# A change to a kernel

A Trainium2 kernel in Tile. Each change is traced through the code before it is run; then its result is given, and at the end why.

## The inputs

From the reference program:

~~~python
D_MODEL = 1024
BATCH = 1
SEQ = 512
DEPTH = 2
CHUNK = 64
D_MIX = D_MODEL
A_WIDTH = D_MIX // 4
A_HEADS = 4
A_HEAD_DIM = A_WIDTH // A_HEADS
A_BLOCK = 128
POOL_WINDOWS = (2, 4, 8, 16)
B_WIDTH = D_MIX // 4
B_GROUP_DIM = B_WIDTH // len(POOL_WINDOWS)
C_WIDTH = D_MIX - A_WIDTH - B_WIDTH
C_HEADS = 8
C_HEAD_DIM = C_WIDTH // C_HEADS
ROPE_BASE = 10000.0
IN_COLS = 2 * A_WIDTH + B_WIDTH + 4 * C_WIDTH
D_FF = ((8 * D_MODEL // 3 + 127) // 128) * 128
CONV_WIDTH = 3
EPS = 1e-6
kernel_name = "hybrid_gmlp_pool_retention_convffn"
_drawn_inputs = setup_inputs
def setup_inputs(seed: int = 0) -> dict:
    key = jax.random.key(seed)
    ks = jax.random.split(key, 20)
    f32 = jnp.float32
    nrm = lambda k, shape, s: jax.random.normal(k, shape, f32) * s
    return {
        "x": jax.random.normal(ks[0], (BATCH, SEQ, D_MODEL), f32),
        "norm1_g": 1.0 + nrm(ks[1], (DEPTH, D_MODEL), 0.05),
        "w_in": nrm(ks[2], (DEPTH, D_MODEL, IN_COLS), D_MODEL ** -0.5),
        "a_vnorm_g": 1.0 + nrm(ks[3], (DEPTH, A_WIDTH), 0.05),
        "a_ws": nrm(ks[4], (DEPTH, A_HEADS, A_BLOCK, A_BLOCK), 0.5 * A_BLOCK ** -0.5),
        "a_bs": 1.0 + nrm(ks[5], (DEPTH, A_HEADS, A_BLOCK), 0.1),
        "b_w": nrm(ks[6], (DEPTH, len(POOL_WINDOWS), B_GROUP_DIM, B_GROUP_DIM), B_GROUP_DIM ** -0.5),
        "b_scale": 1.0 + nrm(ks[7], (DEPTH, B_WIDTH), 0.1),
        "c_norm_g": 1.0 + nrm(ks[8], (DEPTH, C_WIDTH), 0.05),
        "w_out": nrm(ks[9], (DEPTH, D_MIX, D_MODEL), D_MIX ** -0.5),
        "norm2_g": 1.0 + nrm(ks[10], (DEPTH, D_MODEL), 0.05),
        "w_up": nrm(ks[11], (DEPTH, D_MODEL, 2 * D_FF), D_MODEL ** -0.5),
        "conv_w": nrm(ks[12], (DEPTH, CONV_WIDTH, 2 * D_FF), CONV_WIDTH ** -0.5),
        "conv_b": nrm(ks[13], (DEPTH, 2 * D_FF), 0.02),
        "w_down": nrm(ks[14], (DEPTH, D_FF, D_MODEL), D_FF ** -0.5),
        "final_g": 1.0 + nrm(ks[15], (D_MODEL,), 0.05),
    }
def setup_inputs(seed=0):
    import zlib
    import numpy as np
    out = dict(_drawn_inputs(seed))
    spreads = {}
    factors = {'a_vnorm_g': 6.905, 'conv_b': 3.031, 'c_norm_g': 2.773}
    for name, (base, spread) in spreads.items():
        noise = np.random.default_rng([zlib.crc32(name.encode()), seed]).standard_normal(out[name].shape)
        drawn = base * np.exp(spread * noise) if base else spread * noise
        out[name] = __import__('jax').numpy.asarray(drawn.astype(out[name].dtype))
    for name, factor in factors.items():
        out[name] = (out[name] * factor).astype(out[name].dtype)
    return out
~~~

## The kernel

This version passes the check below.

~~~python
from contextlib import ExitStack
import numpy as np
import concourse.bass as bass
import concourse.tile as tile
from concourse import mybir
from concourse._compat import with_exitstack
from concourse.masks import make_identity
F32 = mybir.dt.float32
F32R = mybir.dt.float32r
AF = mybir.ActivationFunctionType
ALU = mybir.AluOpType
AX = mybir.AxisListType
P = 128
D = 1024
T = 512
DEPTH = 2
KT = D // P
NT = T // P
AW = 256
CW = 512
HEADS = 8
DH = 64
CHUNK = 64
DFF = 2816
FT = DFF // P
NHALF = 2
FH = FT // NHALF
WINS = (2, 4, 8, 16)
EPS = 1e-6
C_N1, C_N2, C_VG, C_BS, C_CG, C_CW, C_CB = 0, 8, 16, 18, 20, 24, 24 + 3 * 2 * FT
LC = C_CB + 2 * FT
C_FG = DEPTH * LC
NV = C_FG + KT
SLOTS_PER_LAYER = 96
LOOK = 3
class Weights:
    def __init__(self, tc, ctx, wflat):
        self.nc = tc.nc
        self.w = wflat
        self.raw_pool = ctx.enter_context(tc.tile_pool(name="wraw", bufs=3))
        self.hi_pool = ctx.enter_context(tc.tile_pool(name="whi", bufs=LOOK + 2))
        self.lo_pool = ctx.enter_context(tc.tile_pool(name="wlo", bufs=LOOK + 2))
        self.n = DEPTH * SLOTS_PER_LAYER
        self.next = 0
        self.slots = {}
        self.raw = None
    def first(self, load_x):
        nc = self.nc
        for s in range(4):
            if s % 2 == 0:
                raw = self.raw_pool.tile([P, 2, 2, T], F32, tag="raw", name=f"wr{s}")
            hi = self.hi_pool.tile([P, 2, T], F32R, tag="hi", name=f"wh{s}")
            lo = self.lo_pool.tile([P, 2, T], F32R, tag="lo", name=f"wl{s}")
            for i in range(2):
                r = raw[:, s % 2, i]
                c = (s % 2) * 2 + i
                nc.sync.dma_start(out=r, in_=self.w[s // 2][:, c * T : (c + 1) * T])
                load_x(2 * s + i)
                nc.scalar.copy(hi[:, i], r)
                nc.vector.tensor_tensor(out=lo[:, i], in0=r, in1=hi[:, i].bitcast(F32), op=ALU.subtract)
            self.slots[s] = tuple(t.rearrange("p a (b c) -> p (a b) c", c=P) for t in (hi, lo))
        self.next = 4
    def _emit(self, s):
        nc = self.nc
        if s % 2 == 0:
            self.raw = self.raw_pool.tile([P, 2, KT, P], F32, tag="raw", name=f"wr{s}")
            nc.sync.dma_start(out=self.raw, in_=self.w[s // 2].rearrange("p (a k c) -> p a k c", a=2, k=KT))
        src = self.raw[:, s % 2]
        hi = self.hi_pool.tile([P, KT, P], F32R, tag="hi", name=f"wh{s}")
        lo = self.lo_pool.tile([P, KT, P], F32R, tag="lo", name=f"wl{s}")
        nc.scalar.copy(hi, src)
        nc.vector.tensor_tensor(out=lo, in0=src, in1=hi.bitcast(F32), op=ALU.subtract)
        self.slots[s] = (hi, lo)
        self.slots.pop(s - LOOK - 2, None)
    def get(self, s):
        while self.next < min(self.n, s + LOOK + 1):
            self._emit(self.next)
            self.next += 1
        return self.slots[s]
@with_exitstack
def trunk(ctx: ExitStack, tc: tile.TileContext, xT, wflat, vec, ws_t, bias_t, bw, rope, dmask, cnt, sel, out):
    nc = tc.nc
    cp = ctx.enter_context(tc.tile_pool(name="const", bufs=1))
    lp = ctx.enter_context(tc.tile_pool(name="layer", bufs=1))
    up = ctx.enter_context(tc.tile_pool(name="units", bufs=48))
    pp = ctx.enter_context(tc.tile_pool(name="padded", bufs=4))
    sp = ctx.enter_context(tc.tile_pool(name="small", bufs=4))
    qsp = ctx.enter_context(tc.tile_pool(name="qs", bufs=4))
    psp = ctx.enter_context(tc.tile_pool(name="ps", bufs=8, space=bass.MemoryType.PSUM))
    W = Weights(tc, ctx, wflat)
    def U(name, dt=F32, cols=T):
        return up.tile([P, cols], dt, tag="u", name=name)
    def PS(name):
        return psp.tile([P, T], F32, tag="ps", name=name)
    def f(ap):
        return ap.bitcast(F32)
    def split(src, name, cols=T):
        hi = U(name + "h", F32R, cols)
        lo = U(name + "l", F32R, cols)
        nc.scalar.copy(hi, src)
        nc.vector.tensor_tensor(out=lo, in0=src, in1=f(hi), op=ALU.subtract)
        return hi, lo
    X = []
    vecs = cp.tile([P, NV], F32, name="vecs")
    ident = cp.tile([P, P], F32, name="ident")
    make_identity(nc, ident)
    ones = cp.tile([P, 1], F32, name="ones")
    nc.vector.memset(ones, 1.0)
    eps = cp.tile([P, 1], F32, name="eps")
    nc.vector.memset(eps, EPS)
    selt = cp.tile([P, 2], F32, name="selt")
    nc.gpsimd.dma_start(out=selt, in_=sel)
    cntt = cp.tile([P, 2, 17], F32, name="cntt")
    nc.gpsimd.dma_start(out=cntt, in_=cnt)
    def rsqrt(src, n, scale, name):
        m = sp.tile([P, n], F32, tag="rm", name=name + "m")
        nc.vector.tensor_scalar(out=m, in0=src, scalar1=scale, scalar2=EPS, op0=ALU.mult, op1=ALU.add)
        r0 = sp.tile([P, n], F32, tag="r0", name=name + "a")
        nc.scalar.activation(out=r0, in_=src, func=AF.Sqrt, scale=scale, bias=eps)
        nc.vector.reciprocal(r0, r0)
        nc.vector.tensor_tensor(out=m, in0=m, in1=r0, op=ALU.mult)
        nc.vector.tensor_tensor(out=m, in0=m, in1=r0, op=ALU.mult)
        nc.vector.tensor_scalar(out=m, in0=m, scalar1=-0.5, scalar2=1.5, op0=ALU.mult, op1=ALU.add)
        r = sp.tile([P, n], F32, tag="rr", name=name + "r")
        nc.vector.tensor_tensor(out=r, in0=r0, in1=m, op=ALU.mult)
        return r
    class Norm:
        def __init__(self, name, col):
            self.name, self.col = name, col
            self.h, self.l = [], []
            self.s = None
        def feed(self, k, parts=True):
            n = f"{self.name}_{k}"
            if parts:
                g = vecs[:, self.col + k : self.col + k + 1]
                hi = U(n + "h", F32R)
                lo = U(n + "l", F32R)
                nc.scalar.activation(out=hi, in_=X[k], func=AF.Identity, scale=g)
                nc.vector.scalar_tensor_tensor(out=lo, in0=X[k], scalar=g, in1=f(hi), op0=ALU.mult, op1=ALU.subtract)
                self.h.append(hi)
                self.l.append(lo)
            sq = U(n + "q")
            nc.scalar.activation(out=sq, in_=X[k], func=AF.Square)
            if k == 0:
                self.s = sq
            elif k == KT - 1:
                self.last = sq
            else:
                nc.gpsimd.tensor_tensor(out=self.s, in0=self.s, in1=sq, op=ALU.add)
        def stats(self):
            n = self.name
            ss = PS(n + "ss")
            for b in range(NT):
                bs = slice(b * P, (b + 1) * P)
                nc.tensor.matmul(ss[:, b : b + 1], self.s[:, bs], ones, start=True, stop=False)
                nc.tensor.matmul(ss[:, b : b + 1], self.last[:, bs], ones, start=False, stop=True)
            self.tok = rsqrt(ss[:, :NT], NT, 1.0 / D, n)
        def spread(self, copy=True):
            n = self.name
            rb = PS(n + "rb")
            for b in range(NT):
                nc.tensor.matmul(
                    rb[:, b * P : (b + 1) * P],
                    self.tok[:, b : b + 1].to_broadcast([P, P]),
                    ident,
                    start=True,
                    stop=True,
                )
            self.bc = rb
            if copy:
                self.bc = U(n + "bc")
                nc.scalar.copy(self.bc, rb)
    def mm3(ps, wt, k, xh, xl, first, last):
        hi, lo = wt
        nc.tensor.matmul(ps, hi[:, k, :], xh, start=first, stop=False)
        nc.tensor.matmul(ps, hi[:, k, :], xl, start=False, stop=False)
        nc.tensor.matmul(ps, lo[:, k, :], xh, start=False, stop=last)
    def proj(name, s, hs, ls, order=range(KT)):
        wt = W.get(s)
        ps = PS(name)
        order = list(order)
        for i, k in enumerate(order):
            mm3(ps, wt, k, hs[k], ls[k], i == 0, i == KT - 1)
        return ps
    def token_proj(name, s0, nslots, ncols, hs, ls):
        per = D // ncols
        pack = T // ncols
        full = [PS(f"{name}{b}") for b in range(NT // pack)]
        banks = [full[b // pack][:, (b % pack) * ncols : (b % pack + 1) * ncols] for b in range(NT)]
        for i in range(nslots):
            hi, lo = W.get(s0 + i)
            hi = hi.rearrange("p k c -> p (k c)").rearrange("p (k c) -> p k c", c=ncols)
            lo = lo.rearrange("p k c -> p (k c)").rearrange("p (k c) -> p k c", c=ncols)
            for kk in range(per):
                k = i * per + kk
                for b in range(NT):
                    o = banks[b]
                    bs = slice(b * P, (b + 1) * P)
                    nc.tensor.matmul(o, hs[k][:, bs], hi[:, kk, :], start=k == 0 and b % pack == 0, stop=False)
                    nc.tensor.matmul(o, hs[k][:, bs], lo[:, kk, :], start=False, stop=False)
                    nc.tensor.matmul(o, ls[k][:, bs], hi[:, kk, :], start=False, stop=k == KT - 1 and b % pack == pack - 1)
        return banks
    def mixing(l, nm, nxt):
        base = l * SLOTS_PER_LAYER
        vc = l * LC
        hs, ls = nm.h, nm.l
        def col(c):
            return vecs[:, vc + c : vc + c + 1]
        wst = lp.tile([P, 4, P], F32, tag="wst", name=f"wst{l}")
        nc.gpsimd.dma_start(out=wst, in_=ws_t[l])
        nc.gpsimd.memset(wst[CHUNK:P, :, 0:CHUNK], 0.0)
        bit = lp.tile([P, 2, P], F32, tag="bit", name=f"bit{l}")
        nc.gpsimd.dma_start(out=bit, in_=bias_t[l])
        bwt = lp.tile([P, 2, P], F32, tag="bwt", name=f"bwt{l}")
        nc.gpsimd.dma_start(out=bwt, in_=bw[l])
        cosr, sinr = U(f"cos{l}"), U(f"sin{l}")
        nc.gpsimd.dma_start(out=cosr, in_=rope[0])
        nc.gpsimd.dma_start(out=sinr, in_=rope[1])
        vb = token_proj(f"v{l}_", base, 4, CW, hs, ls)
        nm.stats()
        V = []
        for b in range(NT):
            vf = U(f"vf{l}_{b}")
            nc.scalar.activation(out=vf, in_=vb[b], func=AF.Identity, scale=nm.tok[:, b : b + 1])
            mu = sp.tile([P, HEADS], F32, tag="mu", name=f"mu{l}_{b}")
            v3 = vf.rearrange("p (h e) -> p h e", h=HEADS)
            nc.vector.reduce_sum(mu, v3, axis=AX.X)
            nc.vector.tensor_scalar(out=mu, in0=mu, scalar1=1.0 / DH, scalar2=None, op0=ALU.mult)
            nc.vector.tensor_tensor(out=v3, in0=v3, in1=mu.unsqueeze(2).to_broadcast([P, HEADS, DH]), op=ALU.subtract)
            V.append(split(vf, f"V{l}_{b}"))
        def rotated(name, ps):
            t, w = U(name + "t"), U(name + "w")
            nc.vector.tensor_tensor(out=t, in0=ps, in1=cosr, op=ALU.mult)
            for i in range(4):
                j = i ^ 1
                nc.scalar.copy(w[32 * i : 32 * i + 32], ps[32 * j : 32 * j + 32])
            nc.vector.tensor_tensor(out=w, in0=w, in1=sinr, op=ALU.mult)
            nc.vector.tensor_tensor(out=t, in0=t, in1=w, op=ALU.add)
            return t
        halves = (slice(0, DH), slice(DH, P))
        QS = {}
        def q(p):
            ps = proj(f"q{l}_{p}", base + 4 + 2 * p, hs, ls)
            if p == 0:
                nm.spread()
                nc.vector.tensor_tensor(out=cosr, in0=cosr, in1=nm.bc, op=ALU.mult)
                nc.vector.tensor_tensor(out=sinr, in0=sinr, in1=nm.bc, op=ALU.mult)
            t = rotated(f"rq{l}_{p}", ps)
            qs = [qsp.tile([P, 2, T], F32R, tag="qs", name=f"qs{l}_{p}_{o}") for o in range(2)]
            for o in range(2):
                a, b = halves[o], halves[1 - o]
                nc.scalar.copy(qs[o][a, 0], t[a])
                nc.vector.tensor_tensor(out=qs[o][a, 1], in0=t[a], in1=f(qs[o])[a, 0], op=ALU.subtract)
                nc.sync.dma_start(out=f(qs[o])[b], in_=f(qs[o])[a])
            QS[p] = qs
        def k(p):
            qs = QS.pop(p)
            t = rotated(f"rk{l}_{p}", proj(f"k{l}_{p}", base + 5 + 2 * p, hs, ls))
            for o in range(2):
                a, b = halves[o], halves[1 - o]
                ks = U(f"ks{l}_{p}_{o}", F32R)
                nc.scalar.copy(ks[a], t[a])
                nc.vector.tensor_tensor(out=ks[b], in0=t[a], in1=f(ks)[a], op=ALU.subtract)
                stacks[2 * p + o] = qs[o], ks
        stacks = {}
        S = {}
        y_sb = {}
        yn = {}
        def scores(h):
            qs, ks = stacks.pop(h)
            d0, d1 = U(f"d0_{l}_{h}"), U(f"d1_{l}_{h}")
            nc.gpsimd.dma_start(out=d0, in_=dmask[h, :, :T])
            nc.gpsimd.dma_start(out=d1, in_=dmask[h, :, T:])
            res = []
            for i, blocks in enumerate((((0, 0, 512, 0),), ((1, 128, 384, 0),), ((2, 256, 256, 0), (3, 256, 256, 256)))):
                ps = PS(f"sc{l}_{h}_{i}")
                n = 0
                for j, t0, w, o in blocks:
                    js = slice(j * P, (j + 1) * P)
                    nc.tensor.matmul(ps[:, o : o + w], ks[:, js], qs[:, 0, t0 : t0 + w], start=True, stop=False)
                    nc.tensor.matmul(ps[:, o : o + w], ks[:, js], qs[:, 1, t0 : t0 + w], start=False, stop=True)
                    n = o + w
                sf = U(f"sf{l}_{h}_{i}", F32, n)
                nc.vector.tensor_tensor(out=sf, in0=ps[:, :n], in1=(d1 if i == 2 else d0)[:, :n], op=ALU.mult)
                res.append(split(sf, f"S{l}_{h}_{i}", n))
            S[h] = res
        def ymix(h):
            s = S.pop(h)
            ps = PS(f"y{l}_{h}")
            todo = ((0, 0, 0, 512, 0), (1, 1, 128, 384, 0), (2, 2, 256, 256, 0), (3, 2, 256, 256, 256))
            cs = slice(h * DH, (h + 1) * DH)
            for j, i, t0, w, o in todo:
                sh, sl = s[i]
                vh, vl = V[j]
                dst = ps[:DH, t0 : t0 + w]
                nc.tensor.matmul(dst, vh[:, cs], sh[:, o : o + w], start=j == 0, stop=False)
                nc.tensor.matmul(dst, vh[:, cs], sl[:, o : o + w], start=False, stop=False)
                nc.tensor.matmul(dst, vl[:, cs], sh[:, o : o + w], start=False, stop=j == 3)
            p, odd = divmod(h, 2)
            if not odd:
                y_sb[p] = U(f"ysb{l}_{p}")
            nc.scalar.copy(y_sb[p][odd * DH : odd * DH + DH], ps[:DH])
        yr = {}
        def yvar(p):
            sq = U(f"ysq{l}_{p}")
            nc.scalar.activation(out=sq, in_=y_sb[p], func=AF.Square)
            vps = PS(f"yv{l}_{p}")
            for b in range(NT):
                nc.tensor.matmul(vps[:, 2 * b : 2 * b + 2], sq[:, b * P : (b + 1) * P], selt, start=True, stop=True)
            yr[p] = rsqrt(vps[:, : 2 * NT], 2 * NT, 1.0 / DH, f"yr{l}_{p}")
        def ycat(p):
            r = yr.pop(p)
            rb = PS(f"yb{l}_{p}")
            for b in range(NT):
                for o in range(2):
                    nc.tensor.matmul(
                        rb[o * DH : o * DH + DH, b * P : (b + 1) * P],
                        r[:, 2 * b + o : 2 * b + o + 1].to_broadcast([P, DH]),
                        ident,
                        start=True,
                        stop=True,
                    )
            y = y_sb.pop(p)
            nc.vector.scalar_tensor_tensor(out=y, in0=y, scalar=col(C_CG + p), in1=rb, op0=ALU.mult, op1=ALU.mult)
            g = yn.pop(p)
            nc.vector.tensor_tensor(out=g, in0=g, in1=y, op=ALU.mult)
            cat[4 + p] = split(g, f"c{l}_{4 + p}")
        cat = [None] * KT
        def gate(p):
            ps = proj(f"g{l}_{p}", base + 12 + p, hs, ls)
            g = U(f"gs{l}_{p}")
            nc.vector.tensor_tensor(out=g, in0=ps, in1=nm.bc, op=ALU.mult)
            nc.scalar.activation(out=g, in_=g, func=AF.Silu)
            yn[p] = g
        def pool(i):
            ps = proj(f"xb{l}_{i}", base + 18 + i, hs, ls)
            PAD = 16
            def padded(n):
                t = pp.tile([P, PAD + T], F32, tag="pad", name=f"{n}{l}_{i}")
                nc.gpsimd.memset(t[:, :PAD], 0.0)
                return t
            xb = padded("xbp")
            nc.vector.tensor_tensor(out=xb[:, PAD:], in0=ps, in1=nm.bc, op=ALU.mult)
            pooled = U(f"pl{l}_{i}")
            prev, win, g = xb, 1, 0
            while g < 2:
                cur = padded(f"s{win}_")
                lo = 0 if g == 0 else DH
                nc.vector.tensor_tensor(
                    out=cur[lo:P, PAD:], in0=prev[lo:P, PAD:], in1=prev[lo:P, PAD - win : PAD + T - win], op=ALU.add
                )
                win *= 2
                if win == WINS[2 * i + g]:
                    r = slice(g * DH, (g + 1) * DH)
                    nc.vector.scalar_tensor_tensor(
                        out=pooled[r], in0=cur[r, PAD:], scalar=cntt[r, i, 16:17], in1=xb[r, PAD:],
                        op0=ALU.mult, op1=ALU.subtract,
                    )
                    e = sp.tile([P, 16], F32, tag="edge", name=f"edge{l}_{i}{g}")
                    nc.vector.tensor_tensor(out=e[r], in0=cur[r, PAD : PAD + 16], in1=cntt[r, i, :16], op=ALU.mult)
                    nc.vector.tensor_tensor(out=pooled[r, :16], in0=e[r], in1=xb[r, PAD : PAD + 16], op=ALU.subtract)
                    g += 1
                prev = cur
            return pooled
        def poolmap(i, pooled):
            mp = PS(f"bm{l}_{i}")
            nc.tensor.matmul(mp, bwt[:, i, :], pooled, start=True, stop=True)
            yb = U(f"yb{l}_{i}")
            nc.scalar.activation(out=yb, in_=mp, func=AF.Identity, scale=col(C_BS + i))
            cat[2 + i] = split(yb, f"c{l}_{2 + i}")
        def va_begin():
            ab = token_proj(f"va{l}_", base + 16, 2, AW, hs, ls)
            sv = sp.tile([P, NT], F32, tag="sv", name=f"sv{l}")
            va = []
            for b in range(NT):
                v = U(f"va{l}_{b}", F32, AW)
                nc.scalar.activation(out=v, in_=ab[b], func=AF.Gelu_apprx_tanh, scale=nm.tok[:, b : b + 1])
                junk = U(f"vj{l}_{b}", F32, AW)
                nc.scalar.activation(out=junk, in_=v, func=AF.Square, accum_out=sv[:, b : b + 1])
                va.append(v)
            rv = rsqrt(sv, NT, 1.0 / AW, f"rv{l}")
            for b in range(NT):
                nc.vector.tensor_scalar(out=va[b], in0=va[b], scalar1=rv[:, b : b + 1], scalar2=None, op0=ALU.mult)
            return va
        def spatial(va):
            gp = [PS(f"sg{l}_{i}") for i in range(2)]
            for b in range(NT):
                for h in range(4):
                    nc.tensor.matmul(
                        gp[h // 2][(h % 2) * DH : (h % 2) * DH + DH, b * P : (b + 1) * P],
                        va[b][:, h * DH : (h + 1) * DH],
                        wst[:, h, :],
                        start=True,
                        stop=True,
                    )
            res = []
            for i in range(2):
                o = U(f"sgo{l}_{i}")
                nc.vector.scalar_tensor_tensor(
                    out=o.rearrange("p (b t) -> p b t", b=NT),
                    in0=gp[i].rearrange("p (b t) -> p b t", b=NT),
                    scalar=col(C_VG + i),
                    in1=bit[:, i, :].unsqueeze(1).to_broadcast([P, NT, P]),
                    op0=ALU.mult,
                    op1=ALU.add,
                )
                res.append(o)
            return res
        def acat(i, o):
            ps = proj(f"u{l}_{i}", base + 20 + i, hs, ls)
            u = U(f"us{l}_{i}")
            nc.vector.tensor_tensor(out=u, in0=ps, in1=nm.bc, op=ALU.mult)
            nc.scalar.activation(out=u, in_=u, func=AF.Gelu_apprx_tanh)
            nc.vector.tensor_tensor(out=u, in0=u, in1=o, op=ALU.mult)
            cat[i] = split(u, f"c{l}_{i}")
        q(0)
        k(0)
        q(1)
        k(1)
        scores(0)
        q(2)
        scores(1)
        k(2)
        ymix(0)
        scores(2)
        q(3)
        ymix(1)
        scores(3)
        k(3)
        ymix(2)
        scores(4)
        gate(0)
        yvar(0)
        ymix(3)
        scores(5)
        gate(1)
        ycat(0)
        ymix(4)
        scores(6)
        gate(2)
        yvar(1)
        ymix(5)
        scores(7)
        gate(3)
        ycat(1)
        ymix(6)
        va = va_begin()
        yvar(2)
        ymix(7)
        p0 = pool(0)
        ycat(2)
        p1 = pool(1)
        yvar(3)
        sg = spatial(va)
        poolmap(0, p0)
        acat(0, sg[0])
        ycat(3)
        poolmap(1, p1)
        acat(1, sg[1])
        ch, cl = [c[0] for c in cat], [c[1] for c in cat]
        order = (4, 5, 6, 2, 7, 0, 3, 1)
        banks = {}
        def oproj(m, a, b):
            if m not in banks:
                banks[m] = PS(f"o{l}_{m}")
            wt = W.get(base + 22 + m)
            for i in range(a, b):
                k = order[i]
                mm3(banks[m], wt, k, ch[k], cl[k], i == 0, i == KT - 1)
        oproj(0, 0, KT - 2)
        oproj(1, 0, KT - 2)
        for m in range(KT):
            oproj(m, KT - 2 if m < 2 else 0, KT)
            ps = banks[m]
            nc.vector.tensor_tensor(out=X[m], in0=X[m], in1=ps, op=ALU.add)
            nxt.feed(m)
    def ffn(l, nm, nxt, parts):
        base = l * SLOTS_PER_LAYER + 30
        vc = l * LC
        hs, ls = nm.h, nm.l
        s = base
        up_ps = [proj(f"up{l}_0_0", s, hs, ls)]
        nm.stats()
        up_ps.append(proj(f"up{l}_0_1", s + 1, hs, ls))
        nm.spread()
        for hf in range(NHALF):
            G = []
            for j in range(hf * FH, hf * FH + FH):
                c2 = []
                for which in range(2):
                    n = f"{l}_{j}_{which}"
                    ps = up_ps.pop(0) if up_ps else proj("up" + n, s, hs, ls)
                    s += 1
                    t = which * FT + j
                    w = [vecs[:, vc + C_CW + i * 2 * FT + t : vc + C_CW + i * 2 * FT + t + 1] for i in range(3)]
                    u = U("uu" + n)
                    nc.vector.tensor_tensor(out=u, in0=ps, in1=nm.bc, op=ALU.mult)
                    c = U("cc" + n)
                    nc.scalar.activation(
                        out=c, in_=u, func=AF.Identity, scale=w[2], bias=vecs[:, vc + C_CB + t : vc + C_CB + t + 1]
                    )
                    for d in (1, 2):
                        nc.vector.scalar_tensor_tensor(
                            out=c[:, d:], in0=u[:, : T - d], scalar=w[2 - d], in1=c[:, d:], op0=ALU.mult, op1=ALU.add
                        )
                    if which == 0:
                        nc.scalar.activation(out=c, in_=c, func=AF.Silu)
                    c2.append(c)
                nc.vector.tensor_tensor(out=c2[0], in0=c2[0], in1=c2[1], op=ALU.mult)
                G.append(split(c2[0], f"G{l}_{j}"))
            if hf == NHALF - 1:
                warm = sp.tile([P, 1], F32, tag="warm", name=f"warm{l}")
                nc.scalar.activation(out=warm, in_=eps, func=AF.Sqrt)
            for m in range(KT):
                ps = PS(f"dn{l}_{hf}_{m}")
                for k in range(FH):
                    i = m * FH + k
                    mm3(ps, W.get(s + i // KT), i % KT, G[k][0], G[k][1], k == 0, k == FH - 1)
                nc.vector.tensor_tensor(out=X[m], in0=X[m], in1=ps, op=ALU.add)
                if hf == NHALF - 1:
                    nxt.feed(m, parts)
            s += FH
    nm = Norm("n1_0", C_N1)
    nc.scalar.dma_start(out=vecs, in_=vec)
    def load_x(k):
        xt = cp.tile([P, T], F32, name=f"x{k}")
        nc.sync.dma_start(out=xt, in_=xT[k])
        X.append(xt)
        nm.feed(k)
    W.first(load_x)
    for l in range(DEPTH):
        n2 = Norm(f"n2_{l}", l * LC + C_N2)
        mixing(l, nm, n2)
        last = l == DEPTH - 1
        nm = Norm(f"n1_{l + 1}", C_FG if last else (l + 1) * LC + C_N1)
        ffn(l, n2, nm, not last)
    xg = []
    for k in range(2):
        xg.append(U(f"xg{k}"))
        nc.scalar.activation(out=xg[k], in_=X[k], func=AF.Identity, scale=vecs[:, C_FG + k : C_FG + k + 1])
    nm.stats()
    nm.spread(copy=False)
    rb = nm.bc
    bc = U("fbc")
    nc.scalar.copy(bc, rb)
    for k in reversed(range(KT)):
        o = U(f"fin{k}")
        if k < 2:
            nc.gpsimd.tensor_tensor(out=o, in0=xg[k], in1=bc, op=ALU.mult)
        else:
            nc.vector.scalar_tensor_tensor(
                out=o, in0=X[k], scalar=vecs[:, C_FG + k : C_FG + k + 1], in1=rb, op0=ALU.mult, op1=ALU.mult
            )
        nc.sync.dma_start(out=out[k], in_=o)
def _tables():
    f = np.float32
    half = DH // 2
    inv = f(10000.0) ** (-np.arange(half, dtype=f) / f(half))
    ang = (np.arange(T, dtype=f)[:, None] * inv[None, :]).astype(f)
    c, s = np.cos(ang).T, np.sin(ang).T
    rope = np.stack([np.tile(c, (4, 1)), np.tile(np.concatenate([-s, s]), (2, 1))]).astype(f)
    lg = np.log1p(-np.exp2(-5.0 - np.arange(HEADS, dtype=np.float64)))
    s = np.arange(P)[:, None]
    t = np.arange(T)[None, :]
    ok = (s // CHUNK) <= (t // CHUNK)
    dm = np.where(ok[None], np.exp(lg[:, None, None] * np.abs(t - s)[None]) * DH**-0.5, 0.0)
    z = np.zeros((HEADS, P, P))
    dmask = np.concatenate([dm, dm[:, :, :256], z, dm[:, :, :128]], axis=2).astype(f)
    cnt = np.zeros((P, 2, 17), f)
    for i in range(2):
        for p in range(P):
            w = WINS[2 * i + p // DH]
            cnt[p, i, :16] = 1.0 / np.minimum(np.arange(16) + 1, w)
            cnt[p, i, 16] = 1.0 / w
    sel = np.zeros((P, 2), f)
    sel[:DH, 0] = 1.0
    sel[DH:, 1] = 1.0
    return rope, dmask, cnt, sel
def _pack_weights(w_in, w_out, w_up, w_down):
    slots = []
    def cols(w, idx):
        n = len(idx)
        return w[:, idx].reshape(-1, P, n).transpose(1, 0, 2)
    r = np.arange
    for l in range(DEPTH):
        w = w_in[l]
        v = cols(w, 1792 + r(CW))
        slots += [v[:, 2 * i : 2 * i + 2].reshape(P, D) for i in range(4)]
        for p in range(4):
            slots += [cols(w, b + p * P + r(P)).reshape(P, D) for b in (768, 1280)]
        slots += [cols(w, 2304 + p * P + r(P)).reshape(P, D) for p in range(4)]
        va = cols(w, AW + r(AW))
        slots += [va[:, 4 * i : 4 * i + 4].reshape(P, D) for i in range(2)]
        slots += [cols(w, 512 + p * P + r(P)).reshape(P, D) for p in range(2)]
        slots += [cols(w, p * P + r(P)).reshape(P, D) for p in range(2)]
        slots += [cols(w_out[l], m * P + r(P)).reshape(P, D) for m in range(KT)]
        for hf in range(NHALF):
            for j in range(hf * FH, hf * FH + FH):
                slots += [cols(w_up[l], which * DFF + j * P + r(P)).reshape(P, D) for which in range(2)]
            d = w_down[l][hf * FH * P : (hf + 1) * FH * P]
            d = d.reshape(FH, P, KT, P).transpose(1, 2, 0, 3).reshape(P, FH, D)
            slots += [d[:, i] for i in range(FH)]
    a = np.stack(slots)
    return np.ascontiguousarray(a.reshape(-1, 2, P, D).transpose(0, 2, 1, 3).reshape(-1, P, 2 * D))
def kernel(**inputs):
    import concourse.bacc as _bacc
    from concourse.bass_utils import run_bass_kernel_spmd as _run
    a = {k: np.asarray(v) for k, v in inputs.items()}
    def c(v):
        return v.reshape(-1, P).T
    vec = []
    for l in range(DEPTH):
        vec += [c(a["norm1_g"][l]), c(a["norm2_g"][l]), c(a["a_vnorm_g"][l]), c(a["b_scale"][l]), c(a["c_norm_g"][l])]
        vec += [c(a["conv_w"][l, i]) for i in range(3)] + [c(a["conv_b"][l])]
    vec.append(c(a["final_g"]))
    rope, dmask, cnt, sel = _tables()
    bias_t = np.repeat(a["a_bs"].reshape(DEPTH, 2, 2, 1, P), DH, axis=3).reshape(DEPTH, 2, P, P).transpose(0, 2, 1, 3)
    bw = np.zeros((DEPTH, P, 2, P), a["b_w"].dtype)
    for g in range(4):
        o = (g % 2) * DH
        bw[:, o : o + DH, g // 2, o : o + DH] = a["b_w"][:, g]
    arrays = {
        "xT": a["x"][0].T.reshape(KT, P, T),
        "wflat": _pack_weights(a["w_in"], a["w_out"], a["w_up"], a["w_down"]),
        "vec": np.concatenate(vec, axis=1),
        "ws_t": a["a_ws"].transpose(0, 3, 1, 2),
        "bias_t": bias_t,
        "bw": bw,
        "rope": rope,
        "dmask": dmask,
        "cnt": cnt,
        "sel": sel,
    }
    nc = _bacc.Bacc("TRN2", target_bir_lowering=False, num_devices=1)
    feed, args = {}, []
    for name, v in arrays.items():
        v = np.ascontiguousarray(v)
        feed[f"in_{name}_dram"] = v
        args.append(nc.dram_tensor(f"in_{name}_dram", v.shape, mybir.dt.from_np(v.dtype), kind="ExternalInput").ap())
    args.append(nc.dram_tensor("out_0_dram", (KT, P, T), F32, kind="ExternalOutput").ap())
    with tile.TileContext(nc) as tc:
        trunk(tc, *args)
    r = _run(nc, [feed], core_ids=[0])
    y = r.results[0]["out_0_dram"]
    return np.ascontiguousarray(y.reshape(D, T).T)[None]
~~~

## The check

Each version is built for the chip and then run in the instruction-level simulator with its race detector on. The run must end, and the outputs must be finite and agree with the reference within bounds. A version can fail by a data race, a semaphore race, a deadlock, NaN or inf, wrong values, a read of memory that it has not written, or a refusal by the build. The simulator fills memory that was never written with NaN and refuses most reads of bytes that still belong to an earlier tile. Tile gives a tile its slot at its first write; tiles of one tag take their slots in the order in which the code first writes them, while other ready work may be reordered; a deadlock over slots is found when the kernel is built. The race detector takes semaphore waits and drains, with what follows from them, as order. Queue order serves between TensorE's matmuls and transposes, except in the row-tile case below; on another engine it does not order a compute instruction's write after an earlier compute instruction's read, whatever the distance. It also counts as data races, when nothing orders them, two engines on one PSUM bank and 32-partition quadrant, reads included; two matmuls from different row tiles of one tiling mode into one bank and quadrant; and two Pool instructions in which different Q7 cores both read or both write the same 16 partitions, the cores being counted from each operand's start partition. A wait on an engine's compute instruction covers its earlier compute instructions. Most reads of SBUF or PSUM bytes last written under another tensor's name are refused, padding included.

## Change 1, to the kernel above

~~~diff
--- before.py
+++ after.py
@@ -37,24 +37,21 @@
     def __init__(self, tc, ctx, wflat):
         self.nc = tc.nc
         self.w = wflat
-        self.raw_pool = ctx.enter_context(tc.tile_pool(name="wraw", bufs=3))
+        self.raw_pool = ctx.enter_context(tc.tile_pool(name="wraw", bufs=5))
         self.hi_pool = ctx.enter_context(tc.tile_pool(name="whi", bufs=LOOK + 2))
         self.lo_pool = ctx.enter_context(tc.tile_pool(name="wlo", bufs=LOOK + 2))
         self.n = DEPTH * SLOTS_PER_LAYER
         self.next = 0
         self.slots = {}
-        self.raw = None
     def first(self, load_x):
         nc = self.nc
         for s in range(4):
-            if s % 2 == 0:
-                raw = self.raw_pool.tile([P, 2, 2, T], F32, tag="raw", name=f"wr{s}")
+            raw = self.raw_pool.tile([P, 2, T], F32, tag="raw", name=f"wr{s}")
             hi = self.hi_pool.tile([P, 2, T], F32R, tag="hi", name=f"wh{s}")
             lo = self.lo_pool.tile([P, 2, T], F32R, tag="lo", name=f"wl{s}")
             for i in range(2):
-                r = raw[:, s % 2, i]
-                c = (s % 2) * 2 + i
-                nc.sync.dma_start(out=r, in_=self.w[s // 2][:, c * T : (c + 1) * T])
+                r = raw[:, i]
+                nc.sync.dma_start(out=r, in_=self.w[s, :, i * T : (i + 1) * T])
                 load_x(2 * s + i)
                 nc.scalar.copy(hi[:, i], r)
                 nc.vector.tensor_tensor(out=lo[:, i], in0=r, in1=hi[:, i].bitcast(F32), op=ALU.subtract)
@@ -62,10 +59,8 @@
         self.next = 4
     def _emit(self, s):
         nc = self.nc
-        if s % 2 == 0:
-            self.raw = self.raw_pool.tile([P, 2, KT, P], F32, tag="raw", name=f"wr{s}")
-            nc.sync.dma_start(out=self.raw, in_=self.w[s // 2].rearrange("p (a k c) -> p a k c", a=2, k=KT))
-        src = self.raw[:, s % 2]
+        src = self.raw_pool.tile([P, KT, P], F32, tag="raw", name=f"wr{s}")
+        nc.sync.dma_start(out=src, in_=self.w[s].rearrange("p (k c) -> p k c", k=KT))
         hi = self.hi_pool.tile([P, KT, P], F32R, tag="hi", name=f"wh{s}")
         lo = self.lo_pool.tile([P, KT, P], F32R, tag="lo", name=f"wl{s}")
         nc.scalar.copy(hi, src)
@@ -82,7 +77,7 @@
     nc = tc.nc
     cp = ctx.enter_context(tc.tile_pool(name="const", bufs=1))
     lp = ctx.enter_context(tc.tile_pool(name="layer", bufs=1))
-    up = ctx.enter_context(tc.tile_pool(name="units", bufs=48))
+    up = ctx.enter_context(tc.tile_pool(name="units", bufs=39))
     pp = ctx.enter_context(tc.tile_pool(name="padded", bufs=4))
     sp = ctx.enter_context(tc.tile_pool(name="small", bufs=4))
     qsp = ctx.enter_context(tc.tile_pool(name="qs", bufs=4))
@@ -112,6 +107,8 @@
     nc.gpsimd.dma_start(out=selt, in_=sel)
     cntt = cp.tile([P, 2, 17], F32, name="cntt")
     nc.gpsimd.dma_start(out=cntt, in_=cnt)
+    dmt = cp.tile([P, HEADS, P + T], F32, name="dmt")
+    nc.gpsimd.dma_start(out=dmt, in_=dmask)
     def rsqrt(src, n, scale, name):
         m = sp.tile([P, n], F32, tag="rm", name=name + "m")
         nc.vector.tensor_scalar(out=m, in0=src, scalar1=scale, scalar2=EPS, op0=ALU.mult, op1=ALU.add)
@@ -219,15 +216,26 @@
         vb = token_proj(f"v{l}_", base, 4, CW, hs, ls)
         nm.stats()
         V = []
-        for b in range(NT):
-            vf = U(f"vf{l}_{b}")
-            nc.scalar.activation(out=vf, in_=vb[b], func=AF.Identity, scale=nm.tok[:, b : b + 1])
-            mu = sp.tile([P, HEADS], F32, tag="mu", name=f"mu{l}_{b}")
-            v3 = vf.rearrange("p (h e) -> p h e", h=HEADS)
-            nc.vector.reduce_sum(mu, v3, axis=AX.X)
-            nc.vector.tensor_scalar(out=mu, in0=mu, scalar1=1.0 / DH, scalar2=None, op0=ALU.mult)
-            nc.vector.tensor_tensor(out=v3, in0=v3, in1=mu.unsqueeze(2).to_broadcast([P, HEADS, DH]), op=ALU.subtract)
-            V.append(split(vf, f"V{l}_{b}"))
+        def v_begin():
+            for b in range(NT):
+                vf = U(f"vf{l}_{b}")
+                nc.scalar.activation(out=vf, in_=vb[b], func=AF.Identity, scale=nm.tok[:, b : b + 1])
+                V.append(vf)
+        def v_center(bs):
+            mus = []
+            for b in bs:
+                mu = sp.tile([P, HEADS], F32, tag="mu", name=f"mu{l}_{b}")
+                mus.append(mu)
+                nc.vector.reduce_sum(mu, V[b].rearrange("p (h e) -> p h e", h=HEADS), axis=AX.X)
+            for b, mu in zip(bs, mus):
+                nc.vector.tensor_scalar(out=mu, in0=mu, scalar1=1.0 / DH, scalar2=None, op0=ALU.mult)
+            for b, mu in zip(bs, mus):
+                v3 = V[b].rearrange("p (h e) -> p h e", h=HEADS)
+                nc.vector.tensor_tensor(
+                    out=v3, in0=v3, in1=mu.unsqueeze(2).to_broadcast([P, HEADS, DH]), op=ALU.subtract
+                )
+            for b in bs:
+                V[b] = split(V[b], f"V{l}_{b}")
         def rotated(name, ps):
             t, w = U(name + "t"), U(name + "w")
             nc.vector.tensor_tensor(out=t, in0=ps, in1=cosr, op=ALU.mult)
@@ -245,13 +253,14 @@
                 nm.spread()
                 nc.vector.tensor_tensor(out=cosr, in0=cosr, in1=nm.bc, op=ALU.mult)
                 nc.vector.tensor_tensor(out=sinr, in0=sinr, in1=nm.bc, op=ALU.mult)
+                v_begin()
             t = rotated(f"rq{l}_{p}", ps)
             qs = [qsp.tile([P, 2, T], F32R, tag="qs", name=f"qs{l}_{p}_{o}") for o in range(2)]
             for o in range(2):
                 a, b = halves[o], halves[1 - o]
                 nc.scalar.copy(qs[o][a, 0], t[a])
                 nc.vector.tensor_tensor(out=qs[o][a, 1], in0=t[a], in1=f(qs[o])[a, 0], op=ALU.subtract)
-                nc.sync.dma_start(out=f(qs[o])[b], in_=f(qs[o])[a])
+                nc.gpsimd.dma_start(out=f(qs[o])[b], in_=f(qs[o])[a])
             QS[p] = qs
         def k(p):
             qs = QS.pop(p)
@@ -268,11 +277,8 @@
         yn = {}
         def scores(h):
             qs, ks = stacks.pop(h)
-            d0, d1 = U(f"d0_{l}_{h}"), U(f"d1_{l}_{h}")
-            nc.gpsimd.dma_start(out=d0, in_=dmask[h, :, :T])
-            nc.gpsimd.dma_start(out=d1, in_=dmask[h, :, T:])
             res = []
-            for i, blocks in enumerate((((0, 0, 512, 0),), ((1, 128, 384, 0),), ((2, 256, 256, 0), (3, 256, 256, 256)))):
+            for i, blocks in enumerate((((0, 0, 512, 0),), ((1, 128, 384, 0),), ((3, 256, 256, 0), (2, 256, 256, 256)))):
                 ps = PS(f"sc{l}_{h}_{i}")
                 n = 0
                 for j, t0, w, o in blocks:
@@ -281,13 +287,21 @@
                     nc.tensor.matmul(ps[:, o : o + w], ks[:, js], qs[:, 1, t0 : t0 + w], start=False, stop=True)
                     n = o + w
                 sf = U(f"sf{l}_{h}_{i}", F32, n)
-                nc.vector.tensor_tensor(out=sf, in0=ps[:, :n], in1=(d1 if i == 2 else d0)[:, :n], op=ALU.mult)
+                if i < 2:
+                    nc.vector.tensor_tensor(out=sf, in0=ps[:, :n], in1=dmt[:, h, P : P + n], op=ALU.mult)
+                else:
+                    nc.vector.tensor_tensor(
+                        out=sf.rearrange("p (a t) -> p a t", a=2),
+                        in0=ps.rearrange("p (a t) -> p a t", a=2),
+                        in1=bass.AP(tensor=dmt.tensor, offset=dmt[:, h].offset, ap=[dmt.ap[0], [P, 2], [1, 256]]),
+                        op=ALU.mult,
+                    )
                 res.append(split(sf, f"S{l}_{h}_{i}", n))
             S[h] = res
         def ymix(h):
             s = S.pop(h)
             ps = PS(f"y{l}_{h}")
-            todo = ((0, 0, 0, 512, 0), (1, 1, 128, 384, 0), (2, 2, 256, 256, 0), (3, 2, 256, 256, 256))
+            todo = ((0, 0, 0, 512, 0), (1, 1, 128, 384, 0), (2, 2, 256, 256, 256), (3, 2, 256, 256, 0))
             cs = slice(h * DH, (h + 1) * DH)
             for j, i, t0, w, o in todo:
                 sh, sl = s[i]
@@ -300,10 +314,13 @@
             if not odd:
                 y_sb[p] = U(f"ysb{l}_{p}")
             nc.scalar.copy(y_sb[p][odd * DH : odd * DH + DH], ps[:DH])
+            if odd:
+                ysq[p] = U(f"ysq{l}_{p}")
+                nc.scalar.activation(out=ysq[p], in_=y_sb[p], func=AF.Square)
+        ysq = {}
         yr = {}
         def yvar(p):
-            sq = U(f"ysq{l}_{p}")
-            nc.scalar.activation(out=sq, in_=y_sb[p], func=AF.Square)
+            sq = ysq.pop(p)
             vps = PS(f"yv{l}_{p}")
             for b in range(NT):
                 nc.tensor.matmul(vps[:, 2 * b : 2 * b + 2], sq[:, b * P : (b + 1) * P], selt, start=True, stop=True)
@@ -415,7 +432,9 @@
             cat[i] = split(u, f"c{l}_{i}")
         q(0)
         k(0)
+        v_center((0, 1))
         q(1)
+        v_center((2, 3))
         k(1)
         scores(0)
         q(2)
@@ -430,33 +449,33 @@
         ymix(2)
         scores(4)
         gate(0)
-        yvar(0)
         ymix(3)
         scores(5)
         gate(1)
-        ycat(0)
+        yvar(0)
         ymix(4)
         scores(6)
         gate(2)
-        yvar(1)
+        ycat(0)
         ymix(5)
         scores(7)
         gate(3)
-        ycat(1)
+        yvar(1)
         ymix(6)
         va = va_begin()
-        yvar(2)
+        ycat(1)
         ymix(7)
         p0 = pool(0)
+        yvar(2)
+        p1 = pool(1)
         ycat(2)
-        p1 = pool(1)
         yvar(3)
         sg = spatial(va)
+        acat(0, sg[0])
         poolmap(0, p0)
-        acat(0, sg[0])
         ycat(3)
+        acat(1, sg[1])
         poolmap(1, p1)
-        acat(1, sg[1])
         ch, cl = [c[0] for c in cat], [c[1] for c in cat]
         order = (4, 5, 6, 2, 7, 0, 3, 1)
         banks = {}
@@ -564,8 +583,7 @@
     t = np.arange(T)[None, :]
     ok = (s // CHUNK) <= (t // CHUNK)
     dm = np.where(ok[None], np.exp(lg[:, None, None] * np.abs(t - s)[None]) * DH**-0.5, 0.0)
-    z = np.zeros((HEADS, P, P))
-    dmask = np.concatenate([dm, dm[:, :, :256], z, dm[:, :, :128]], axis=2).astype(f)
+    dmask = np.concatenate([np.zeros((HEADS, P, P)), dm], axis=2).astype(f).transpose(1, 0, 2)
     cnt = np.zeros((P, 2, 17), f)
     for i in range(2):
         for p in range(P):
@@ -600,8 +618,7 @@
             d = w_down[l][hf * FH * P : (hf + 1) * FH * P]
             d = d.reshape(FH, P, KT, P).transpose(1, 2, 0, 3).reshape(P, FH, D)
             slots += [d[:, i] for i in range(FH)]
-    a = np.stack(slots)
-    return np.ascontiguousarray(a.reshape(-1, 2, P, D).transpose(0, 2, 1, 3).reshape(-1, P, 2 * D))
+    return np.stack(slots)
 def kernel(**inputs):
     import concourse.bacc as _bacc
     from concourse.bass_utils import run_bass_kernel_spmd as _run
~~~

### Trace

1. Diff, in order.
- `wraw`: 3 bufs to 5; a raw tile shrinks from 8 KiB (a slot pair) to 4 KiB (one slot). `first` and `_emit` index `self.w[s]`, and `self.raw` goes.
- `units` (tag `u`, 2 KiB each): 48 bufs to 39.
- New const tile `dmt` [P, 8, 640], one gpsimd DMA.
- V: the per-block loop is split into `v_begin` (inside `q(0)`) and `v_center`, called after `k(0)` and `q(1)`.
- The `qs` duplicate DMA moves from sync to gpsimd.
- `scores`: `d0`/`d1` go; blocks 2 and 3 swap halves; the mask comes from `dmt`, one operand being a hand-built AP.
- `ymix`: offsets swap; `ysq` is written there instead of in `yvar`.
- Call order of `yvar`, `ycat`, `acat`, `poolmap` changes.
- Host: new `dmask` layout; `_pack_weights` returns `np.stack(slots)`.

2. Weights. The stack is [192, 128, 1024]. `first` takes `self.w[s, :, i*T:(i+1)*T]` for s = 0..3, which are k-tiles 2i and 2i+1 of 256 columns for neither side of a pair; each is simply the 512-column half i of slot s. Formerly s = 1, i = 0 gave c = 2, columns 1024..1535 of pair 0, which is slot 1 columns 0..511: the same bytes. `_emit(95)` and `_emit(191)` read rows 95 and 191, in bounds. Each raw tile, in `first` each half of it, is written by its DMA before ScalarE and VectorE read it. Data agree.

3. SBUF sum per partition, with 32-byte rounding. const: X 16384, vecs 408·4 = 1632, ident 512, ones/eps/selt 96, cntt 160, dmt 20480, giving 39264. layer 4096. units 39·2048 = 79872. padded 4·2112 = 8448. small about 1024. qs 16384. raw, hi, lo 3·20480 = 61440. Total 210528 bytes, against the about 208 KiB usable per partition that the Trainium skill's "SBUF — State Buffer" page gives. The old sum is 212576. It fits, so space raises no refusal.

4. Mask. `dmt[:, h]` is 128 zeros and then dm[0..511]. For i = 0 and 1, `P : P + n` reads dm[0..n-1], as before. For i = 2 the AP starts at h·640 with steps [128, 2], [1, 256]. Row a = 0 is zeros(128), dm[0..127]: block 3 at t = 256..511, s = 384, where the first 128 tokens must be masked and the rest has distance dm[0..127]. Row a = 1 is dm[0..255]: block 2 at t = 256. The last element for h = 7 is 4480 + 128 + 255 = 4863, below 5120. Dim 0 is `dmt.ap[0]`, the later dims stay within the partition row. `ymix` reads block 2 at o = 256 and block 3 at o = 0, which matches.

5. V. Is `V[b]` split before use? `ymix(0)` is called after both `v_center` calls. `vb` banks: four PS banks stay held until `v_begin`; within `q(0)`, `n1_0ss`, q0 and rb add at most three. 4 + 3 = 7 of 8, so it closes. `mu` has 4 bufs and two are live at a time.

6. `qs`. The DMA reads half a after its ScalarE and VectorE writers, and writes half b of the same tile; the tile dependency tracking orders it. `ysq[p]` is written when `odd` and popped in `yvar(p)`; for p = 0, `ymix(1)` precedes `yvar(0)`, and for p = 3 `ymix(7)` precedes `yvar(3)`. `ycat(p)` always follows `yvar(p)` and `gate(p)`. The `ysq = {}` line runs before any call to `ymix`.

7. Does 39 suffice for tag `u` in mixing? Base load: h and l 16, cos and sin 2, bc 1, V 8: 27. At `scores(1)`: ks1..ks3 3, S0 6, so 36; S1_0 leaves 38, and i = 1 wants sf, hi, lo. Program order would reach 41. Other ready work may move, however: the i = 2 score matmuls free ks1, and `ymix(0)`'s matmuls need only a PSUM bank (sc1_2, k2, y0: three banks) and free S0's six. The same escape exists at `scores(2)`..`scores(7)`. At `ymix(6)`, y_sb3 would be the 40th, with `ymix(7)` matmuls able to free S7 and V using about five banks. Tight, but no closed cycle found here.

8. At the output projection: cat 16, next norm's h and l 16, s, last and a transient sq: 35. Fits.

9. Does 39 suffice in `ffn`? Take l = 0, hf = 0. hs and ls are 16 tiles, needed again by the hf = 1 `proj` calls. `nm.spread()` copies, so bc is 1, also needed in hf = 1. Base 17. Each `G.append(split(...))` keeps 2. At j = 0 that is 17; at j = 5, 27; at j = 10, 17 + 20 = 37.
   For j = 10, which = 0: uu takes 38, cc takes 39, uu is freed after the d = 2 tap: 38. which = 1: uu takes 39. Then `c = U("cc" + n)` is first written by the activation reading `u`, so uu is still live: a 40th slot is required. The old 48 covered it.

10. Can reordered work free one of the 39? cc0 is released only after the product with cc1. uu1 is released only after the taps into cc1. hs, ls and bc wait for hf = 1, whose `up` PSUM tiles follow eight `dn` tiles and whose weights follow the down weights. The G tiles: G[0]..G[9] are each read by all m = 0..7. The eight banks could perhaps hold partial `dn` sums for k = 0..9, so the weights decide. m = 7, k = 0 is i = 77, weight slot s + 9. hi and lo have LOOK + 2 = 5 bufs, so s + 9 needs s + 4 released. Slot s + 4 holds i = 32..39, and i = 32 is m = 2, k = 10, which reads G[10]. G[10] is the split of the product that needs cc1. The cycle closes: cc1, G slot, weight s + 9, weight s + 4, G[10], cc1.

11. The cycle needs no particular schedule: 39 tiles are held and the next first write in tag order is the 40th. Slot deadlock is found when the kernel is built, before any simulated value or race. The mask, weights and space checks gave no earlier refusal; the hand-built AP is the only residual risk there. The forecast is a deadlock over the `units` slots at the last column pair of the first FFN half.

Verdict before the run: it deadlocks (chance of passing: 4 in 100).

### Result

The version deadlocked.

~~~text
DeadlockException: Deadlock detected!
Tile s1_1_1_5969 (needed by I-5970, InstMemset from kernel.py::357) is waiting for a slot of tag 'pad' of pool 'padded' (bufs=4); all of that tag's slots are held by s1_1_0_5905, s2_1_0_5912, xbp1_0_5901, xbp1_1_5965.
Tile cc0_10_1_2961 (needed by I-2962, InstActivation from kernel.py::518) is waiting for a slot of tag 'u' of pool 'units' (bufs=39); all of that tag's slots are held by G0_0h_2166, G0_0l_2167, G0_1h_2246, G0_1l_2247, G0_2h_2326, G0_2l_2327, G0_3h_2406, G0_3l_2407, G0_4h_2486, G0_4l_2487, G0_5h_2566, G0_5l_2567, G0_6h_2646, G0_6l_2647, G0_7h_2726, G0_7l_2727, G0_8h_2806, G0_8l_2807, G0_9h_2886, G0_9l_2887, cc0_10_0_2923, n2_0_0h_1811, n2_0_0l_1812, n2_0_1h_1824, n2_0_1l_1825, n2_0_2h_1863, n2_0_2l_1864, n2_0_3h_1902, n2_0_3l_1903, n2_0_4h_1941, n2_0_4l_1942, n2_0_5h_1980, n2_0_5l_1981, n2_0_6h [cut]
Tile wh59_3097 (needed by I-3099, InstTensorCopy from kernel.py::66) is waiting for a slot of tag 'hi' of pool 'whi' (bufs=5); all of that tag's slots are held by wh53_2892, wh54_2930, wh56_3003, wh57_3035, wh58_3067.
Tile wr64_3253 (needed by I-3254, InstDMACopy from kernel.py::63) is waiting for a slot of tag 'raw' of pool 'wraw' (bufs=5); all of that tag's slots are held by wr59_3095, wr60_3127, wr61_3159, wr62_3191, wr63_3221.
If the tiles on a line above must be live at the same time, raise bufs= for their tag or give some of them another tag.
  line 658, in kernel: with tile.TileContext(nc) as tc:
~~~

## Trying a fix

Steps 9 to 11 found this fault: `cc0_10_1` is the 40th tile for the 39 slots of tag `u`. The printed holders include `G0_0h` to `G0_9l` and `cc0_10_0`; the list is cut. The waits on `wh59`, `wr64` and likely `s1_1_1` follow. One more `units` slot is needed.

~~~diff
--- before.py
+++ after.py
@@ -78,5 +78,5 @@
     cp = ctx.enter_context(tc.tile_pool(name="const", bufs=1))
     lp = ctx.enter_context(tc.tile_pool(name="layer", bufs=1))
-    up = ctx.enter_context(tc.tile_pool(name="units", bufs=39))
+    up = ctx.enter_context(tc.tile_pool(name="units", bufs=40))
     pp = ctx.enter_context(tc.tile_pool(name="padded", bufs=4))
     sp = ctx.enter_context(tc.tile_pool(name="small", bufs=4))
~~~

Both FFN halves peak at 37 + `cc0`, `uu1`, `cc1` = 40. Later `cc0` with the two new G tiles is 40 again, since `uu1` and `cc1` are gone by then. Space rises by 2048 to 212576 bytes, equal to the old sum and about 250 under the limit. Layer 0's mixing got through with 39. The risks left are layer 1's slot order and a race or wrong value that the deadlock hid. Chance of passing: 88 in 100.

The patched version passed the check.

The run confirms that one more `units` slot cures the fault, with no second one behind it; the patched version was not run on a chip. It keeps the change whole and gives up one of the nine slots that had been cut. "Both FFN halves peak at" 40 is false. In the second half the last `proj` frees `hs` and `ls` before `uu1` is written, so that half needs at most 39.

## Why change 1 failed

The deciding rule is Tile's: a tile takes its slot at its first write, in code order within a tag. An activation whose output is a new tile, as `c` here, therefore needs a slot for it while its input `u` is still live. With `bufs=48` the first FFN half's peak of 40 left eight slots spare, so the down projection never had to run early to release a G pair.

On a chip. The build stops while the instructions are being ordered, so no program exists and nothing reaches a chip.

The trace in hindsight. The forecast was right. Steps 9 and 10 decided it.
Step 10, "s + 9 needs s + 4 released": slots are not released in a fixed rotation, and the stop comes earlier, at s + 7 (`wh59`). Slot 55 holds no k = 10 product and is already free, but slots 53, 54, 56, 57 and 58 all wait for G[10] and fill the five bufs, so the cycle stands.
Step 2, "k-tiles 2i and 2i+1 of 256 columns": half i of slot s is k-tile 2s + i, 512 columns wide.
The failing run shows that layer 0's mixing did not block first with 39. Of layer 1's mixing, the message shows only padded tiles, whose memsets ran ahead; its `units` load was not reached with 39, and in the patched version it ran with 40.
Step 8, "s, last and a transient sq: 35": `last` is itself the square of k = 7, and it and the last h and l are written only after the last `oproj` has freed the `cat` tiles. In code order the peak there is 32, at k = 6: 16 `cat` tiles, 14 of h and l, `s` and one square. The conclusion that it fits stands.

To carry over. When a Tile pool's `bufs` is cut, count the tiles live at each phase's peak, including the new one whose first write still reads an older one. Then check whether work that could run early is itself blocked by another tag's slots, here the weight tiles.
